# Gated linear-recurrence layer, three-group attention, and two gated feed-forward blocks

A Trainium2 kernel in raw Bass, and a series of changes to it. Each change is traced through the code, then its result is given.

Five engine programs run side by side and are ordered only by counting semaphores: SP loads, PE multiplies and transposes, ACT and DVE evacuate PSUM and do the pointwise work, and Pool takes the inverse square roots. The recurrence layer loops over `NGRP` = 4 groups of 256 channels and adds each group's output product into `x`. A feed-forward block of `NF` = 22 column blocks follows with two alternating buffers, then attention loops over `KT` = 8 head pairs, and a second feed-forward block ends the program. The eight PSUM banks are shared by the phases, so each bank's reader must be finished before PE writes that bank again.

## The inputs

The reference program's inputs, by name, type and shape:

~~~text
x: float32 [1, 256, 1024]
a_norm_g: float32 [1, 1024]
a_mu: float32 [1, 6, 1024]
a_w_r: float32 [1, 1024, 1024]
a_w_k: float32 [1, 1024, 1024]
a_w_v: float32 [1, 1024, 1024]
a_w0: float32 [1, 1024]
a_w1: float32 [1, 1024, 64]
a_w2: float32 [1, 64, 1024]
a_a0: float32 [1, 1024]
a_a1: float32 [1, 1024, 64]
a_a2: float32 [1, 64, 1024]
a_v0: float32 [0, 1024]
a_v1: float32 [0, 1024, 32]
a_v2: float32 [0, 32, 1024]
a_g1: float32 [1, 1024, 160]
a_g2: float32 [1, 160, 1024]
a_k_k: float32 [1, 1024]
a_k_a: float32 [1, 1024]
a_r_k: float32 [1, 16, 64]
a_lnx_g: float32 [1, 1024]
a_lnx_b: float32 [1, 1024]
a_w_o: float32 [1, 1024, 1024]
kv_norm_g: float32 [1024]
w_kv: float32 [1024, 6144]
k_norm_g: float32 [3, 64]
b_norm_g: float32 [1, 1024]
b_w_q: float32 [1, 1024, 3072]
b_q_norm_g: float32 [1, 3, 64]
b_w_o: float32 [1, 1024, 1024]
f_norm_g: float32 [2, 1024]
f_w_gu: float32 [2, 1024, 5632]
f_w_down: float32 [2, 2816, 1024]
~~~

## The kernel

This version passes the check below. Parts that the changes do not touch are left out, as marked.

~~~python
import math
import numpy as np
import concourse.bass as bass
from concourse import mybir
from contextlib import ExitStack
F32 = mybir.dt.float32
I32 = mybir.dt.int32
ALU = mybir.AluOpType
ACT = mybir.ActivationFunctionType
AX = mybir.AxisListType
P = 128
D, T = 1024, 256
KT, RT = D // P, T // P
HD, NH = 64, D // 64
LW, LG = 64, 160
FF = -(-8 * D // (3 * 256)) * 256
NF = FF // P
GROUPS = ((128, 1), (512, 4), (2048, 16))
NG = len(GROUPS)
QW = NG * D
KAPPA = math.exp(-0.5)
RMS_EPS, LNX_EPS = 1e-6, 64e-5
LEVELS = 7
NEG = -1e30
SCALE = HD ** -0.5
ROWS = ["mu0", "mu1", "mu2", "mu3", "mu4", "mu5", "w0", "a0", "k_k", "k_a", "r_k", "lnx_g", "lnx_b"]
NR = len(ROWS)
# ... lines 28 to 55 left out
CONSTS = constants()
CAT = {}
# ... lines 58 to 61 left out
NCONST = _at
def program(nc, ins, out):
    ctx = ExitStack()
    with ctx:
        def sb(name, shape, dt=F32):
            return ctx.enter_context(nc.sbuf_tensor(name, shape, dt))
        def sem(name):
            return ctx.enter_context(nc.semaphore(name))
# ... lines 70 to 82 left out
        def C(name):
            a, n = CAT[name]
            return cst[:, a:a + n]
        ident, halves = C("ident"), C("halves")
        class Carve:
            def __init__(self, at=0):
                self.at = at
            def take(self, size, pattern=None, **k):
                v = work[:, self.at:self.at + size]
                self.at += size
                assert self.at <= 25600, self.at
                return v.rearrange(pattern, **k) if pattern else v
        bank = [ctx.enter_context(nc.psum_tensor(f"bank{i}", [P, 512], F32)) for i in range(3)]
        wide = ctx.enter_context(nc.psum_tensor("wide", [P, 1024], F32))
        bank += [wide[:, 0:512], wide[:, 512:1024]]
        bank += [ctx.enter_context(nc.psum_tensor(f"bank{i}", [P, 512], F32)) for i in range(5, 8)]
        bank = [b[:, :] for b in bank]
        names = {}
        def S(name):
            if name not in names:
                names[name] = sem(name)
            return names[name]
# ... lines 105 to 107 left out
        M = work[:, 0:8 * 512].rearrange("p (u m t) -> p u m t", u=8, m=4)
# ... lines 109 to 161 left out
        NGRP = D // 256
# ... lines 163 to 200 left out
        def _(sp):
            sp.dma_start(x[:, :, :], ins["x"][0].rearrange("(r p) d -> p r d", p=P)).then_inc(s_x, 16)
            def load_gain(i, src):
                sp.dma_start(gain[:, i, :], src.partition_broadcast(P)).then_inc(s_gain[i], 16)
            load_gain(0, ins["a_norm_g"][0])
            sp.dma_start(cst[:, :], ins["const"]).then_inc(s_const, 16)
            for i in range(6):
                sp.dma_start(rows[i:i + 1, :], ins["a_mu"][0][i:i + 1, :]).then_inc(s_rows, 16)
# ... lines 209 to 216 left out
            def load_mix(it):
                for i, free in ((1, "pe_k"), (0, "pe_r"), (2, "pe_v")):
# ... lines 219 to 221 left out
                    sp.dma_start(wmix[:, i, :].rearrange("p (k n) -> p k n", k=KT),
                                 cols[i][:, :, bass.ds(c0, 256)]).then_inc(s_wm[i], 16)
                if it is not None:
                    sp.wait_ge(S("pe_z"), it * 2)
                    sp.wait_ge(S("pe_g"), it)
                c0 = 0 if it is None else it * 256
                sp.dma_start(w2s[:, :], ins["a_w2"][0][:, bass.ds(c0, 256)]).then_inc(s_l2, 16)
                sp.dma_start(a2s[:, :], ins["a_a2"][0][:, bass.ds(c0, 256)]).then_inc(s_l2, 16)
                sp.dma_start(g2s[:, 0, :], ins["a_g2"][0][0:P, bass.ds(c0, 256)]).then_inc(s_l2, 16)
                sp.dma_start(g2s[0:LG - P, 1, :], ins["a_g2"][0][P:LG, bass.ds(c0, 256)]).then_inc(s_l2, 16)
                if it is not None:
                    sp.wait_ge(S("pe_wo"), it * 4)
                sp.dma_start(wmix[:, 3, :].rearrange("p (n d) -> p n d", n=2),
                             wo_rows[0 if it is None else bass.ds(it, 1)] if it is None
                             else wo_rows[bass.ds(it, 1)].rearrange("a p n d -> p (a n) d")).then_inc(s_wm[3], 16)
            load_mix(None)
            with sp.Fori(1, NGRP) as it:
                load_mix(it)
            def load_ffn(layer, f, b, n, first):
                gu = ins["f_w_gu"][layer].rearrange("(k p) (m n) -> p m k n", p=P, m=2)
                if not first:
                    sp.wait_ge(S("pe_gu"), n[0])
                for m in range(2):
                    sp.dma_start(gus[b][:, :, m, :], gu[:, m, :, bass.ds(f * P, P)]).then_inc(s_gu[b], 16)
                if not first:
                    sp.wait_ge(S("pe_dn"), n[1])
                sp.dma_start(dns[b], ins["f_w_down"][layer][bass.ds(f * P, P), :]).then_inc(s_dn[b], 16)
            def ffn(layer):
                base = layer * NF
                for b in range(2):
                    load_ffn(layer, b, b, None, True)
                with sp.Fori(1, NF // 2) as i:
                    for b in range(2):
                        done = i * 2 + (base + b - 1)
                        load_ffn(layer, i * 2 + b, b, (done, done), False)
# ... lines 257 to 263 left out
            def load_qkv(p, first):
                for i, free in enumerate(("pe_pk", "pe_pq", "pe_pv")):
                    if not first:
                        sp.wait_ge(S(free), p * 2)
                    c0 = 0 if first else p * P
                    for g in range(NG):
                        sp.dma_start(wqkv[i][:, :, g, :], srcs[i][:, :, g, bass.ds(c0, P)]).then_inc(s_qkv[i], 16)
            sp.wait_ge(S("dve_ffn"), 1)
            for w, n in ((0, "k_norm_g"), (1, "b_q_norm_g")):
# ... lines 273 to 288 left out
        def _(pe):
            def mm(o, a, b, start=True, stop=True):
                return pe.matmul(o, a, b, start=start, stop=stop)
            def turn_rows(src, n0):
                for r in range(RT):
                    pe.wait_ge(S(src[1]), n0 + r + 1)
                    for j in range(2):
                        for q in range(4):
                            k = 4 * j + q
                            m = pe.transpose(bank[2 * r + j][:, q * P:(q + 1) * P], src[0][:, r, k * P:(k + 1) * P], ident)
                        m.then_inc(S("pe_turned"), 1)
            pe.wait_ge(s_const, 16)
            pe.wait_ge(s_rows, 16 * NR)
            for k in range(KT):
# ... lines 303 to 318 left out
                mm(bank[2][:, 0:T], g1s[:, k, 0:P], xs[2][:, k, :], k == 0, k == KT - 1)
            for k in range(KT):
                m = mm(bank[3][0:LG - P, 0:T], g1s[:, k, P:LG], xs[2][:, k, :], k == 0, k == KT - 1)
            m.then_inc(S("pe_lora"), 1)
            def project(b, i, src, name):
                for n in range(2):
                    for k in range(KT):
                        w = wmix[:, i, :].rearrange("p (k n) -> p k n", k=KT)[:, k, n * P:(n + 1) * P]
                        m = mm(bank[b][:, n * T:(n + 1) * T], w, src[:, k, :], k == 0, k == KT - 1)
                m.then_inc(S(name), 1)
            def unit(nn, h):
                return 2 * nn + h
            def group(it):
                pe.wait_ge(s_l2, it * 64 + 64)
                pe.wait_ge(S("act_lora"), 4)
                for n in range(2):
                    m = mm(bank[0][:, n * T:(n + 1) * T], w2s[:, n * P:(n + 1) * P], tw[0:LW, :])
                m.then_inc(S("pe_z"), 1)
                for n in range(2):
                    m = mm(bank[1][:, n * T:(n + 1) * T], a2s[:, n * P:(n + 1) * P], ta[0:LW, :])
                m.then_inc(S("pe_z"), 1)
                pe.wait_ge(s_wm[1], it * 16 + 16)
                pe.wait_ge(S("dve_mix"), 1)
                project(2, 1, xk, "pe_k")
                pe.wait_ge(s_wm[0], it * 16 + 16)
                pe.wait_ge(S("dve_mix"), 2)
                project(4, 0, xr, "pe_r")
                pe.wait_ge(S("act_sq"), it + 1)
                mm(bank[3], halves, sq.rearrange("p n t -> p (n t)")).then_inc(S("pe_ss"), 1)
                pe.wait_ge(s_wm[2], it * 16 + 16)
                pe.wait_ge(S("dve_mix"), 3)
# ... lines 350 to 367 left out
                for c in range(2):
                    for nn in range(2):
                        for h in range(2):
# ... lines 371 to 377 left out
                            m = mm(b[:, 256:512], kP[hp, nn, c * P:(c + 1) * P], rhs)
                            m.then_inc(S("pe_mats"), 1)
                pe.wait_ge(S("act_vn"), it + 1)
                pe.wait_ge(S("dve_mats"), it * 8 + 4)
# ... lines 382 to 410 left out
                def hcols(v, u):
                    return v[:, u * HD:(u + 1) * HD]
# ... lines 413 to 444 left out
                        m = mm(o, M[:, 4 + u, 1, :], UUs[:, 1, n, hh], False, h == 1)
                m.then_inc(S("pe_o"), 1)
                pe.wait_ge(S("dve_on"), it + 1)
                for n in range(2):
                    for c in range(2):
                        m = pe.transpose(bank[6][:, (2 * n + c) * P:(2 * n + c + 1) * P], on[:, c, n, :], ident)
                m.then_inc(S("pe_on"), 1)
                pe.wait_ge(S("dve_y"), it + 1)
                pe.wait_ge(s_wm[3], it * 16 + 16)
                for r in range(RT):
                    for j in range(2):
                        for n in range(2):
                            w = wmix[:, 3, :].rearrange("p (n d) -> p n d", n=2)[:, n, j * 512:(j + 1) * 512]
                            m = mm(bank[(0, 1, 2, 5)[2 * r + j]], yT[:, n, r * P:(r + 1) * P], w, n == 0, n == 1)
                        m.then_inc(S("pe_wo"), 1)
                pe.wait_ge(S("dve_xadd"), it * 4 + 4)
            with pe.Fori(0, NGRP) as it:
                group(it)
            def ffn(layer):
                base = layer * NF
                turn_rows((fhn, "dve_hn"), RT * (1 + layer))
                t0 = 2 + 2 * layer
                pe.wait_ge(S("act_turned"), (4, 6)[layer])
                pe.wait_ge(S("dve_turned"), (4, 6)[layer])
                def gate_up(f, b, n, done):
                    pe.wait_ge(s_gu[b], n * 32)
                    if done is not None:
                        pe.wait_ge(S("dve_act"), done)
                    for m_ in range(2):
                        for k in range(KT):
                            m = mm(bank[4 + b][:, m_ * T:(m_ + 1) * T], gus[b][:, k, m_, :], fhT[:, k, :], k == 0, k == KT - 1)
                    m.then_inc(S("pe_gu"), 1)
                def down(f, b, n, first=False, last=False):
                    pe.wait_ge(S("dve_act"), f + base + 1)
                    pe.wait_ge(s_dn[b], n * 16)
                    for r in range(RT):
                        for j in range(2):
                            m = mm(bank[2 * r + j], aT[:, b, r * P:(r + 1) * P], dns[b][:, j * 512:(j + 1) * 512], first, last)
                    m.then_inc(S("pe_dn"), 1)
                n0 = layer * (NF // 2)
                gate_up(0, 0, n0 + 1, None)
                gate_up(1, 1, n0 + 1, None)
                down(0, 0, n0 + 1, first=True)
                gate_up(2, 0, n0 + 2, base + 1)
                down(1, 1, n0 + 1)
                with pe.Fori(1, NF // 2 - 1) as i:
                    gate_up(2 * i + 1, 1, i + (n0 + 1), i * 2 + base)
                    down(2 * i, 0, i + (n0 + 1))
                    gate_up(2 * i + 2, 0, i + (n0 + 2), i * 2 + (base + 1))
                    down(2 * i + 1, 1, i + (n0 + 1))
                i = NF // 2 - 1
                gate_up(2 * i + 1, 1, n0 + i + 1, 2 * i + base)
                down(2 * i, 0, n0 + i + 1)
                down(2 * i + 1, 1, n0 + i + 1, last=True)
            ffn(0)
            pe.wait_ge(S("dve_ffn"), 1)
            turn_rows((ahn, "dve_ahn"), 0)
            for r in range(RT):
                pe.wait_ge(S("dve_ahn"), RT + r + 1)
                for j in range(2):
                    for q in range(4):
                        k = 4 * j + q
                        m = pe.transpose(bank[4 + 2 * r + j][:, q * P:(q + 1) * P], ahn2[:, r, k * P:(k + 1) * P], ident)
                    m.then_inc(S("pe_turned"), 1)
            pe.wait_ge(S("act_aturned"), 4)
            pe.wait_ge(S("dve_aturned"), 4)
            def heads(p):
                def proj(i, src, name):
                    for r in range(RT):
                        if i == 0:
                            pe.wait_ge(s_qkv[0], p * 48 + 48)
                        elif i == 1:
                            pe.wait_ge(S("dve_kn"), p * 4 + r + 1)
                            pe.wait_ge(s_qkv[1], p * 48 + 48)
                        else:
                            pe.wait_ge(S("dve_kn"), p * 4 + r + 3)
                            pe.wait_ge(s_qkv[2], p * 48 + 48)
                        for k in range(KT):
                            m = mm(bank[r][:, 0:384], src[:, k, r * P:(r + 1) * P],
                                   wqkv[i][:, k, :, :].rearrange("p g n -> p (g n)"), k == 0, k == KT - 1)
                        m.then_inc(S(name), 1)
                def turn_qk(w):
                    for r in range(RT):
                        pe.wait_ge(S("dve_kr"), p * 4 + 2 * w + r + 1)
                        if w == 1:
                            pe.wait_ge(S("act_qkT"), p * 4 + r + 1)
                        for g in range(NG):
                            m = pe.transpose(bank[5 + r][:, g * P:(g + 1) * P], akr[:, r, g * P:(g + 1) * P], ident)
                        m.then_inc(S("pe_qkT"), 1)
                proj(0, khT, "pe_pk")
                proj(1, qhT, "pe_pq")
                turn_qk(0)
                proj(2, khT, "pe_pv")
                turn_qk(1)
                def score(i):
                    h, r = i // 2, i % 2
                    if i >= 2:
                        pe.wait_ge(S("dve_sm"), p * 4 + i - 1)
                    hp = slice(h * HD, (h + 1) * HD)
                    w = (r + 1) * P
                    for g in range(NG):
                        o = bank[2][:, g * P:(g + 1) * P] if r == 0 else wide[:, g * T:(g + 1) * T]
                        m = mm(o, qTt[hp, g, r * P:(r + 1) * P], kTt[hp, g, 0:w])
                    m.then_inc(S("pe_s"), 1)
                def turn_p(i):
                    h, r = i // 2, i % 2
                    pe.wait_ge(S("act_p"), p * 4 + i + 1)
                    if i > 0:
                        pe.wait_ge(S("act_pT"), p * 4 + i)
                    n = NG * (r + 1)
                    for j in range(n):
                        b = bank[5 + j // 4]
                        m = pe.transpose(b[:, j % 4 * P:(j % 4 + 1) * P], pr[:, i % 2, j * P:(j + 1) * P], ident)
                    m.then_inc(S("pe_pT"), 1)
                def values(i):
                    h, r = i // 2, i % 2
                    pe.wait_ge(S("act_pT"), p * 4 + i + 1)
                    n = NG * (r + 1)
                    for j in range(n):
                        g, s = j // (r + 1), j % (r + 1)
                        m = mm(bank[7][:, i * HD:(i + 1) * HD], pT[:, i % 2, j * P:(j + 1) * P],
                               Vs[:, s, g * P + h * HD:g * P + (h + 1) * HD], j == 0, j == n - 1)
                    if i == 3:
                        m.then_inc(S("pe_o2"), 1)
                pe.wait_ge(S("act_qkT"), p * 4 + 4)
                pe.wait_ge(S("act_Vs"), p * 2 + 2)
                score(0)
                score(1)
                score(2)
                turn_p(0)
                score(3)
                values(0)
                turn_p(1)
                values(1)
                turn_p(2)
                values(2)
                turn_p(3)
                values(3)
                pe.wait_ge(S("act_ao"), p * 4 + 4)
                for r in range(RT):
                    m = pe.transpose(bank[7][:, 256 + r * P:256 + (r + 1) * P], ao[:, r, :], ident)
                m.then_inc(S("pe_oT"), 1)
            with pe.Fori(0, KT) as p:
                heads(p)
            pe.wait_ge(s_wo, 16)
            pe.wait_ge(S("act_oT"), KT)
            for r in range(RT):
                for j in range(2):
                    for k in range(KT):
                        m = mm(bank[2 * r + j], oT[:, k, r * P:(r + 1) * P], wo_v[:, k, j * 512:(j + 1) * 512], k == 0, k == KT - 1)
                    m.then_inc(S("pe_awo"), 1)
            ffn(1)
        @block.scalar
        def _(act):
            def A(o, i, f, **k):
                return act.activation(o, i, f, **k)
            def squares(n):
                for r in range(RT):
                    if n or r:
                        act.wait_ge(S("act_ss"), n * RT + r)
                    A(work[:, 25600 - 1024:25600], x[:, r, :], ACT.Square, accum_out=small[:, r:r + 1]).then_inc(S("act_ss"), 1)
            act.wait_ge(s_x, 16)
            squares(0)
            def turned(dst, b0, n0, done):
                for r in range(RT):
                    act.wait_ge(S("pe_turned"), n0 + 2 * r + 2)
                    A(dst[:, 4:8, r * P:(r + 1) * P], bank[b0 + 2 * r + 1].rearrange("p (q t) -> p q t", q=4), ACT.Copy).then_inc(S(done), 1)
            turned(hT, 0, 0, "act_turned")
            act.wait_ge(S("pe_lora"), 1)
            A(tw[0:LW, :], bank[0][0:LW, 0:T], ACT.Tanh).then_inc(S("act_lora"), 1)
            act.wait_ge(S("pe_lora"), 2)
            A(ta[0:LW, :], bank[1][0:LW, 0:T], ACT.Copy).then_inc(S("act_lora"), 1)
            act.wait_ge(S("pe_lora"), 3)
            A(tg[:, 0, :], bank[2][:, 0:T], ACT.Sigmoid).then_inc(S("act_lora"), 1)
            A(tg[0:LG - P, 1, :], bank[3][0:LG - P, 0:T], ACT.Sigmoid).then_inc(S("act_lora"), 1)
            def pgc(n, name):
                i = ROWS.index(name)
                return pg[:, n, i:i + 1]
            def group(it):
                act.wait_ge(S("dve_pg"), it + 1)
                act.wait_ge(S("pe_z"), it * 2 + 1)
                for n in range(2):
                    m = A(sz[:, n, :], bank[0][:, n * T:(n + 1) * T], ACT.Sigmoid, bias=pgc(n, "w0"))
                m.then_inc(S("act_sz"), 1)
                act.wait_ge(S("pe_z"), it * 2 + 2)
                for n in range(2):
                    m = A(sa[:, n, :], bank[1][:, n * T:(n + 1) * T], ACT.Sigmoid, bias=pgc(n, "a0"))
                m.then_inc(S("act_sa"), 1)
                act.wait_ge(S("pe_k"), it + 1)
                for n in range(2):
                    A(kkr[:, n, :], bank[2][:, n * T:(n + 1) * T], ACT.Copy, scale=pgc(n, "k_k"))
                    m = A(sq[:, n, :], bank[2][:, n * T:(n + 1) * T], ACT.Square, scale=pgc(n, "k_k"))
                m.then_inc(S("act_sq"), 1)
                act.wait_ge(S("dve_G"), it + 1)
                A(E1[:, :, :], Gc[:, :, :], ACT.Exp, scale=-KAPPA).then_inc(S("act_E"), 1)
                A(En.rearrange("p (q t) -> p q t", q=4), Gc[:, :, 1:129], ACT.Exp, scale=KAPPA).then_inc(S("act_E"), 1)
                A(gsm[:, 2:4], gsm[:, 0:2], ACT.Exp, scale=-KAPPA).then_inc(S("act_E"), 1)
                act.wait_ge(S("dve_ssm"), it + 1)
                A(nrm, rn, ACT.Sqrt).then_inc(S("act_nrm"), 1)
                act.wait_ge(S("pe_v"), it + 1)
                A(vT, bank[5], ACT.Copy).then_inc(S("act_v"), 1)
                act.wait_ge(S("pe_g"), it + 1)
                A(gT, bank[6], ACT.Copy).then_inc(S("act_g"), 1)
                act.wait_ge(S("pe_tv"), it + 1)
                A(Vn.rearrange("p c n i -> p (c n i)"), bank[0], ACT.Copy).then_inc(S("act_vn"), 1)
                act.wait_ge(S("pe_tk"), it + 1)
                A(kPn.rearrange("p n i -> p (n i)"), bank[1][:, 0:256], ACT.Copy)
                A(bPn.rearrange("p n i -> p (n i)"), bank[1][:, 256:512], ACT.Copy).then_inc(S("act_kn"), 1)
                act.wait_ge(S("pe_z0"), it + 1)
                A(Zs, bank[6][:, 0:256], ACT.Copy).then_inc(S("act_z"), 1)
                for l in range(LEVELS - 1):
                    for q in range(2):
                        act.wait_ge(S("pe_T"), it * 12 + 2 * l + q + 1)
                        A(Ts[:, 4 * q:4 * q + 4, :], bank[4 + q].rearrange("p (u t) -> p u t", u=4), ACT.Copy).then_inc(S("act_T"), 1)
                for c in range(2):
                    if c == 1:
                        act.wait_ge(S("pe_z1"), it + 1)
                        A(Zs, bank[4][:, 0:256], ACT.Copy).then_inc(S("act_z"), 1)
                    act.wait_ge(S("pe_uu"), it * 2 + c + 1)
                    A(UUs[:, c, :, :].rearrange("p n i -> p (n i)"), bank[(1, 5)[c]][:, 0:256], ACT.Copy).then_inc(S("act_uu"), 1)
                act.wait_ge(S("dve_oc"), it + 1)
                A(osq, oc, ACT.Square).then_inc(S("act_osq"), 1)
            with act.Fori(0, NGRP) as it:
                group(it)
            def ffn(layer):
                base = layer * NF
                act.wait_ge(S("dve_xadd") if layer == 0 else S("dve_awo"), 4 * NGRP if layer == 0 else 4)
                squares((1, 3)[layer])
                turned(fhT, 0, (4, 16)[layer], "act_turned")
                with act.Fori(0, NF // 2) as i:
                    for b in range(2):
                        act.wait_ge(S("pe_gu"), i * 2 + (base + b + 1))
                        A(sg[:, b, :], bank[4 + b][:, 0:T], ACT.Silu).then_inc(S("act_sg"), 1)
            ffn(0)
            act.wait_ge(S("dve_ffn"), 1)
            squares(2)
            turned(khT, 0, 8, "act_aturned")
            turned(qhT, 4, 12, "act_aturned")
            def heads(p):
                for w in range(2):
                    for r in range(RT):
                        act.wait_ge(S("pe_pk" if w == 0 else "pe_pq"), p * 2 + r + 1)
                        A(asq, bank[r][:, 0:384], ACT.Square).then_inc(S("act_asq"), 1)
                        act.wait_ge(S("dve_ass"), p * 4 + 2 * w + r + 1)
                for r in range(RT):
                    act.wait_ge(S("pe_qkT"), p * 4 + r + 1)
                    A(kTt[:, :, r * P:(r + 1) * P], bank[5 + r][:, 0:384].rearrange("p (g t) -> p g t", g=3), ACT.Copy).then_inc(S("act_qkT"), 1)
                for r in range(RT):
                    act.wait_ge(S("pe_pv"), p * 2 + r + 1)
                    A(Vs[:, r, :], bank[r][:, 0:384], ACT.Copy).then_inc(S("act_Vs"), 1)
                for r in range(RT):
                    act.wait_ge(S("pe_qkT"), p * 4 + r + 3)
                    A(qTt[:, :, r * P:(r + 1) * P], bank[5 + r][:, 0:384].rearrange("p (g t) -> p g t", g=3), ACT.Copy).then_inc(S("act_qkT"), 1)
                def probs(i):
                    r = i % 2
                    n = NG * (r + 1) * P
                    act.wait_ge(S("dve_nm"), p * 4 + i + 1)
                    A(pr[:, i % 2, 0:n], pr[:, i % 2, 0:n], ACT.Exp, bias=asm[:, 4 + i:5 + i], scale=SCALE,
                      accum_out=asm[:, 8 + i:9 + i]).then_inc(S("act_p"), 1)
                def copy_pT(i):
                    r = i % 2
                    act.wait_ge(S("pe_pT"), p * 4 + i + 1)
                    n = NG * (r + 1) * P
                    m = A(pT[:, i % 2, 0:min(n, 512)], bank[5][:, 0:min(n, 512)], ACT.Copy)
                    if n > 512:
                        m = A(pT[:, i % 2, 512:n], bank[6][:, 0:n - 512], ACT.Copy)
                    m.then_inc(S("act_pT"), 1)
                probs(0)
                probs(1)
                copy_pT(0)
                probs(2)
                copy_pT(1)
                probs(3)
                copy_pT(2)
                copy_pT(3)
                act.wait_ge(S("pe_o2"), p + 1)
                act.wait_ge(S("dve_rden"), p + 1)
                for i in range(4):
                    h, r = i // 2, i % 2
                    A(ao[:, r, h * HD:(h + 1) * HD], bank[7][:, i * HD:(i + 1) * HD], ACT.Copy,
                      scale=asm[:, 12 + i:13 + i]).then_inc(S("act_ao"), 1)
                act.wait_ge(S("pe_oT"), p + 1)
                A(oT[:, bass.ds(p, 1), :].rearrange("p k t -> p (k t)"), bank[7][:, 256:512], ACT.Copy).then_inc(S("act_oT"), 1)
            with act.Fori(0, KT) as p:
                heads(p)
            ffn(1)
        @block.vector
        def _(dve):
            def tt(o, a, b, op):
                return dve.tensor_tensor(o, a, b, op)
            def stt(o, a, s, b, op0, op1):
                return dve.scalar_tensor_tensor(o, a, s, b, op0, op1)
            chain = S("dve_step")
            steps = [0]
            def then(m, it=None, n=0):
                m.then_inc(chain, 1)
            class Seq:
                def __init__(self, base=0):
                    self.n = base
                    self.per = 0
                    self.it = None
                def start(self, it, per):
                    self.it, self.per, self.k = it, per, 0
                def mark(self, m):
                    m.then_inc(chain, 1)
                    if self.it is None:
                        self.n += 1
                    else:
                        self.k += 1
                def sync(self):
                    if self.it is None:
                        dve.wait_ge(chain, self.n)
                    else:
                        dve.wait_ge(chain, self.it * self.per + (self.n + self.k))
                def end(self, count):
                    assert self.k == self.per, (self.k, self.per)
                    self.n += count * self.per
                    self.it = None
            q = Seq()
            def step(m):
                q.mark(m)
                q.sync()
            step(dve.memset(onec[:, :], 1.0))
            dve.memset(mhalf[:, :], -0.5).then_inc(S("dve_mhalf"), 1)
            dve.wait_ge(s_const, 16)
            tri_f = C("tri").rearrange("p (m t) -> p m t", m=4)
            step(dve.tensor_copy(trib[:, :, :], tri_f))
            def rstd(n, outs, name, first_gain):
                for r in range(RT):
                    dve.wait_ge(S("act_ss"), n * RT + r + 1)
                dve.tensor_scalar(small[:, 2:4], small[:, 0:2], 1.0 / D, RMS_EPS, ALU.mult, ALU.add).then_inc(S("dve_ms"), 1)
                dve.wait_ge(S("pool_rs"), n + 1)
                for o, gi in outs:
                    dve.wait_ge(s_gain[gi], first_gain[gi])
                    for r in range(RT):
                        stt(o[:, r, :], x[:, r, :], small[:, 4 + r:5 + r], gain[:, gi, :], ALU.mult, ALU.mult).then_inc(S(name), 1)
            def turned(dst, b0, n0, done):
                for r in range(RT):
                    dve.wait_ge(S("pe_turned"), n0 + 2 * r + 1)
                    dve.tensor_copy(dst[:, 0:4, r * P:(r + 1) * P], bank[b0 + 2 * r].rearrange("p (q t) -> p q t", q=4)).then_inc(S(done), 1)
# ... lines 785 to 803 left out
            def pgc(n, name):
                i = ROWS.index(name)
                return pg[:, n, i:i + 1]
            def v4(a):
                return a.rearrange("p (q t) -> p q t", q=4)
            def v8(a):
                return a.rearrange("p (u i) -> p u i", u=8)
            def flat(a):
                return a.rearrange("p n t -> p (n t)")
            def group(it):
                if True:
                    q.mark(dve.tensor_copy(pg[:, :, 0:NR], par[:, bass.ds(it * 2, 2), :]))
                    dve.tensor_copy(pg[:, :, NR:NR + 1].rearrange("p n o -> p (n o)"), omk[:, bass.ds(it * 2, 2)]).then_inc(S("dve_pg"), 1)
                    q.sync()
                    dve.wait_ge(S("dve_pg"), it + 1)
# ... lines 819 to 825 left out
                g1 = Gs.rearrange("p (n c) t -> p n c t", n=2)
                tt(gsm[:, 0:2], g0[:, :, 0, 128], g1[:, :, 1, 64], ALU.add).then_inc(S("dve_G"), 1)
                dve.wait_ge(S("act_sa"), it + 1)
                for n in range(2):
# ... lines 830 to 840 left out
                arf = ar.rearrange("p n c m t -> p (n c) m t")
                tt(arf[:, :, 1, :], v4(bank[4]), E1[:, :, 1:129], ALU.mult)
                dve.wait_ge(S("pe_ss"), it + 1)
                dve.tensor_scalar(rn, bank[3], 1e-24, None, ALU.max).then_inc(S("dve_ssm"), 1)
                dve.wait_ge(S("act_nrm"), it + 1)
                step(dve.reciprocal(rn, nrm))
                step(tt(kn, flat(kkr), rn, ALU.mult))
                q.mark(tt(bb, kn, flat(sa), ALU.mult))
                stt(arf[:, :, 0, :], v4(kn), -1.0, E1[:, :, 0:128], ALU.mult, ALU.mult)
                q.sync()
                tt(flat(bP), bb, En, ALU.mult).then_inc(S("dve_scaled"), 1)
                dve.wait_ge(S("pe_bonus"), it + 1)
                dve.wait_ge(S("act_v"), it + 1)
                tt(bv, bank[7], vT, ALU.mult)
                for u in range(8):
                    dve.wait_ge(S("pe_mats"), it * 8 + (u + 1))
                    dve.memset(gsm[:, 48 + u:49 + u], 0.0)
                    dve.copy_predicated(M[:, u, :, :], trib[:, :, :], bank[2 + u % 4].rearrange("p (m t) -> p m t", m=4)).then_inc(S("dve_mats"), 1)
                idb = ident.rearrange("p (o t) -> p o t", o=1).broadcast_to([P, 4, P])
                for l in range(LEVELS):
                    for h in range(2):
                        dve.wait_ge(S("pe_X"), it * 14 + 2 * l + h + 1)
                        tt(Xs[:, 4 * h:4 * h + 4, :], bank[h].rearrange("p (u t) -> p u t", u=4),
                           levels[:, l:l + 1, :].broadcast_to([P, 4, P]), ALU.mult).then_inc(S("dve_X"), 1)
                    for h in range(2):
                        dve.wait_ge(S("pe_U"), it * 14 + 2 * l + h + 1)
                        tt(Us[:, 4 * h:4 * h + 4, :], bank[2 + h].rearrange("p (u t) -> p u t", u=4),
                           idb if l == 0 else Us[:, 4 * h:4 * h + 4, :], ALU.add).then_inc(S("dve_U"), 1)
                dve.wait_ge(S("pe_S"), it + 1)
                for n in range(2):
                    m = stt(St[:, n, :], bank[2][:, n * P:(n + 1) * P], gsm[:, 2 + n:3 + n], halves, ALU.mult, ALU.mult)
                m.then_inc(S("dve_S"), 1)
                dve.wait_ge(S("pe_o"), it + 1)
                step(dve.tensor_reduce(gsm[:, 8:16], v8(bank[3]), AX.X, ALU.add))
                step(dve.tensor_scalar(gsm[:, 16:24], gsm[:, 8:16], 1.0 / HD, None, ALU.mult))
                mu = gsm[:, 16:24].rearrange("p (u o) -> p u o", o=1).broadcast_to([P, 8, HD])
                tt(v8(oc), v8(bank[3]), mu, ALU.subtract).then_inc(S("dve_oc"), 1)
                dve.wait_ge(S("act_osq"), it + 1)
                step(dve.tensor_reduce(gsm[:, 24:32], v8(osq), AX.X, ALU.add))
                dve.tensor_scalar(gsm[:, 32:40], gsm[:, 24:32], 1.0 / HD, LNX_EPS, ALU.mult, ALU.add).then_inc(S("dve_var"), 1)
                dve.wait_ge(S("pool_ors"), it + 1)
                rs = gsm[:, 40:48].rearrange("p (u o) -> p u o", o=1).broadcast_to([P, 8, HD])
                tt(v8(on.rearrange("p c n i -> p (c n i)")), v8(oc), rs, ALU.mult).then_inc(S("dve_on"), 1)
                dve.wait_ge(S("pe_on"), it + 1)
# ... lines 885 to 890 left out
                for i in range(4):
                    dve.wait_ge(S("pe_wo"), it * 4 + i + 1)
                    xv_ = x[:, i // 2, (i % 2) * 512:(i % 2 + 1) * 512]
                    tt(xv_, bank[(0, 1, 2, 5)[i]], xv_, ALU.add).then_inc(S("dve_xadd"), 1)
            PER = 13
            with dve.Fori(0, NGRP) as it:
                q.start(it, PER)
                group(it)
            q.end(NGRP)
            def ffn(layer):
                base = layer * NF
                rstd((1, 3)[layer], [(fhn, (1, 0)[layer])], "dve_hn", ((16, 16), (48, 32))[layer])
                turned(fhT, 0, (4, 16)[layer], "dve_turned")
                with dve.Fori(0, NF // 2) as i:
                    for b in range(2):
                        dve.wait_ge(S("act_sg"), i * 2 + (base + b + 1))
                        tt(aT[:, b, :], sg[:, b, :], bank[4 + b][:, T:2 * T], ALU.mult).then_inc(S("dve_act"), 1)
                dve.wait_ge(S("pe_dn"), base + NF)
                for i in range(4):
                    xv_ = x[:, i // 2, (i % 2) * 512:(i % 2 + 1) * 512]
                    m = tt(xv_, bank[i], xv_, ALU.add)
                m.then_inc(S("dve_ffn"), 1)
# ... lines 913 to 927 left out
            def heads(p):
                for w in range(2):
                    for r in range(RT):
                        j = 2 * w + r
                        bk = bank[r][:, 0:384]
                        dve.wait_ge(S("act_asq"), p * 4 + j + 1)
                        dve.tensor_reduce(asm[:, 16:22], asq.rearrange("p (g d) -> p g d", g=6), AX.X, ALU.add).then_inc(S("dve_ass"), 1)
                        dve.wait_ge(S("dve_ass"), p * 4 + j + 1)
                        dve.tensor_scalar(asm[:, 24:30], asm[:, 16:22], 1.0 / HD, RMS_EPS, ALU.mult, ALU.add).then_inc(S("dve_av"), 1)
                        dve.wait_ge(S("pool_ars"), p * 4 + j + 1)
                        rs = asm[:, 32:38].rearrange("p (g o) -> p g o", o=1).broadcast_to([P, 6, HD])
                        tt(akn.rearrange("p g h d -> p (g h) d"), bk.rearrange("p (g d) -> p g d", g=6), rs, ALU.mult).then_inc(S("dve_kn"), 1)
                        dve.wait_ge(S("dve_kn"), p * 4 + j + 1)
                        cosb = rot[:, w, 0, r, :, :].rearrange("p g (o d) -> p g o d", o=1).broadcast_to([P, NG, 2, HD])
                        q.mark(tt(am1[:, :, :, :], akn[:, :, :, :], cosb, ALU.mult))
                        for a, b in ((0, 32), (32, 0)):
                            sinb = rot[:, w, 1, r, :, a:a + 32].rearrange("p g (o d) -> p g o d", o=1).broadcast_to([P, NG, 2, 32])
                            m = tt(am2[:, :, :, a:a + 32], akn[:, :, :, b:b + 32], sinb, ALU.mult)
                        step(m)
                        if w == 1:
                            dve.wait_ge(S("pe_qkT"), p * 4 + r + 1)
                        tt(akr[:, r, :], am1.rearrange("p g h d -> p (g h d)"), am2.rearrange("p g h d -> p (g h d)"), ALU.add).then_inc(S("dve_kr"), 1)
                for i in range(4):
                    r = i % 2
                    n = NG * (r + 1) * P
                    dve.wait_ge(S("pe_s"), p * 4 + i + 1)
                    if i >= 2:
                        dve.wait_ge(S("pe_pT"), p * 4 + i - 1)
                    dve.memset(asm[:, 48 + i:49 + i], 0.0)
                    src = bank[2][:, 0:n] if r == 0 else wide[:, 0:n]
                    dve.tensor_tensor_reduce(pr[:, i % 2, 0:n], src, C(f"mask{r}"), 1.0, 3.0 * NEG, ALU.add, ALU.max,
                                             asm[:, i:i + 1]).then_inc(S("dve_sm"), 1)
                    dve.wait_ge(S("dve_sm"), p * 4 + i + 1)
                    dve.tensor_scalar(asm[:, 4 + i:5 + i], asm[:, i:i + 1], -SCALE, None, ALU.mult).then_inc(S("dve_nm"), 1)
                dve.wait_ge(S("act_p"), p * 4 + 4)
                dve.reciprocal(asm[:, 12:16], asm[:, 8:12]).then_inc(S("dve_rden"), 1)
            with dve.Fori(0, KT) as p:
                q.start(p, 8)
                heads(p)
            q.end(KT)
            for i in range(4):
                dve.wait_ge(S("pe_awo"), i + 1)
                xv_ = x[:, i // 2, (i % 2) * 512:(i % 2 + 1) * 512]
                tt(xv_, bank[i], xv_, ALU.add).then_inc(S("dve_awo"), 1)
            ffn(1)
        @block.gpsimd
        def _(pool):
            pool.wait_ge(S("dve_mhalf"), 1)
            def root(dst, src, n):
                return pool.tensor_tensor(dst, src, mhalf[:, 0:n], ALU.pow)
            def norm_root(n):
                pool.wait_ge(S("dve_ms"), n + 1)
                root(small[:, 4:6], small[:, 2:4], 2).then_inc(S("pool_rs"), 1)
            norm_root(0)
            with pool.Fori(0, NGRP) as it:
                pool.wait_ge(S("dve_var"), it + 1)
                root(gsm[:, 40:48], gsm[:, 32:40], 8).then_inc(S("pool_ors"), 1)
            norm_root(1)
            norm_root(2)
            with pool.Fori(0, KT) as p:
                for j in range(4):
                    pool.wait_ge(S("dve_av"), p * 4 + j + 1)
                    root(asm[:, 32:38], asm[:, 24:30], 6).then_inc(S("pool_ars"), 1)
            norm_root(3)
INS = ["x", "a_norm_g", "a_mu", "a_w_r", "a_w_k", "a_w_v", "a_w0", "a_w1", "a_w2", "a_a0", "a_a1", "a_a2",
       "a_g1", "a_g2", "a_k_k", "a_k_a", "a_r_k", "a_lnx_g", "a_lnx_b", "a_w_o", "kv_norm_g", "w_kv", "k_norm_g",
       "b_norm_g", "b_w_q", "b_q_norm_g", "b_w_o", "f_norm_g", "f_w_gu", "f_w_down"]
def kernel(**inputs):
# ... lines 996 to 1000 left out
    for name in INS + ["const"]:
        a = table if name == "const" else np.ascontiguousarray(inputs[name])
        arrays[f"in_{name}"] = a
        args[name] = nc.dram_tensor(f"in_{name}", a.shape, mybir.dt.from_np(a.dtype), kind="ExternalInput").ap()
    out = nc.dram_tensor("out", (1, T, D), F32, kind="ExternalOutput").ap()
# ... lines 1006 to 1009 left out
~~~

## The check

Each version is built for the chip and then run in the instruction-level simulator with its race detector on. The run must end, and the outputs must be finite and agree with the reference within bounds. A version can fail by a data race (a PSUM bank conflict among them), a semaphore race, a deadlock, NaN or inf, wrong values, a read of memory that it has not written, or a refusal by the build. The simulator fills memory that was never written with NaN and refuses most reads of bytes that still belong to an earlier tile.

## Change 1, to the kernel above

~~~diff
--- before.py
+++ after.py
@@ -331,6 +331,7 @@
             def group(it):
                 pe.wait_ge(s_l2, it * 64 + 64)
                 pe.wait_ge(S("act_lora"), 4)
+                pe.wait_ge(S("dve_xadd"), it * 4)
                 for n in range(2):
                     m = mm(bank[0][:, n * T:(n + 1) * T], w2s[:, n * P:(n + 1) * P], tw[0:LW, :])
                 m.then_inc(S("pe_z"), 1)
@@ -457,7 +458,6 @@
                             w = wmix[:, 3, :].rearrange("p (n d) -> p n d", n=2)[:, n, j * 512:(j + 1) * 512]
                             m = mm(bank[(0, 1, 2, 5)[2 * r + j]], yT[:, n, r * P:(r + 1) * P], w, n == 0, n == 1)
                         m.then_inc(S("pe_wo"), 1)
-                pe.wait_ge(S("dve_xadd"), it * 4 + 4)
             with pe.Fori(0, NGRP) as it:
                 group(it)
             def ffn(layer):
@@ -512,6 +512,7 @@
                 def proj(i, src, name):
                     for r in range(RT):
                         if i == 0:
+                            pe.wait_ge(S("act_Vs"), p * 2)
                             pe.wait_ge(s_qkv[0], p * 48 + 48)
                         elif i == 1:
                             pe.wait_ge(S("dve_kn"), p * 4 + r + 1)
@@ -582,7 +583,7 @@
                 values(3)
                 pe.wait_ge(S("act_ao"), p * 4 + 4)
                 for r in range(RT):
-                    m = pe.transpose(bank[7][:, 256 + r * P:256 + (r + 1) * P], ao[:, r, :], ident)
+                    m = pe.transpose(bank[5][:, r * P:(r + 1) * P], ao[:, r, :], ident)
                 m.then_inc(S("pe_oT"), 1)
             with pe.Fori(0, KT) as p:
                 heads(p)
@@ -724,7 +725,7 @@
                     A(ao[:, r, h * HD:(h + 1) * HD], bank[7][:, i * HD:(i + 1) * HD], ACT.Copy,
                       scale=asm[:, 12 + i:13 + i]).then_inc(S("act_ao"), 1)
                 act.wait_ge(S("pe_oT"), p + 1)
-                A(oT[:, bass.ds(p, 1), :].rearrange("p k t -> p (k t)"), bank[7][:, 256:512], ACT.Copy).then_inc(S("act_oT"), 1)
+                A(oT[:, bass.ds(p, 1), :].rearrange("p k t -> p (k t)"), bank[5][:, 0:T], ACT.Copy).then_inc(S("act_oT"), 1)
             with act.Fori(0, KT) as p:
                 heads(p)
             ffn(1)
~~~

The wait on `dve_xadd` moves from the end of PE's `group` to its start, `proj(0)` gains a wait on `act_Vs`, and the `ao` transposes with the `oT` copy move from `bank[7]` to `bank[5]`. Two things are to be checked: whether `turn_qk(0)` of the next `heads` overwrites `bank[5]` only after the `oT` copy, and whether the last group's `dve_xadd` reads precede `turn_rows` in `ffn(0)`.

PE ends `heads(p)` with two `ao` transposes into columns 0 to 255 of `bank[5]`, and ACT, after `pe_oT` reaches `p + 1`, copies `bank[5][:, 0:T]`, the same 256 columns. Before that, `values(3)` has waited for `act_pT`, so `copy_pT(3)` has left the bank. In the next trip `turn_qk(0)` waits for `dve_kr`, which DVE raises only after `act_asq` from ACT's first `Square` of that trip. This `Square` is queued behind the copy, and the Trainium skill's page "PSUM — Partial Sum Buffer" gives ScalarE a strict FIFO queue. The overwrite follows the read. The new `act_Vs` count `p * 2` was already awaited before `score(0)` one trip earlier, so it blocks nothing.

In the loop PE waits for `dve_xadd` at 0, 4, 8 and 12. ACT's `ffn(0)` waits for `4 * NGRP`, 16, before `squares(1)`. `rstd` needs those two `act_ss` counts before it writes `fhn` and raises `dve_hn`, and `turn_rows` waits for `dve_hn` at 3 and 4. All sixteen additions precede its transposes.

Verdict: it passes the check.

Result: the version passed the check.

## Change 2, to the kernel above

~~~diff
--- before.py
+++ after.py
@@ -457,7 +457,6 @@
                             w = wmix[:, 3, :].rearrange("p (n d) -> p n d", n=2)[:, n, j * 512:(j + 1) * 512]
                             m = mm(bank[(0, 1, 2, 5)[2 * r + j]], yT[:, n, r * P:(r + 1) * P], w, n == 0, n == 1)
                         m.then_inc(S("pe_wo"), 1)
-                pe.wait_ge(S("dve_xadd"), it * 4 + 4)
             with pe.Fori(0, NGRP) as it:
                 group(it)
             def ffn(layer):
~~~

The change removes PE's wait on `dve_xadd` at the end of `group`, leaving the rest of the loop as it was. Two things are to be checked: whether the next group's `w2s` and `a2s` products reach `bank[0]` and `bank[1]` only after DVE's additions into `x` have read them, and whether `turn_rows` in `ffn(0)` starts only after the last group's additions.

At the end of a group PE writes four output products into banks 0, 1, 2 and 5 and raises `pe_wo` after each. DVE's addition `i` waits for `it * 4 + i + 1` of `pe_wo`, reads its bank and raises `dve_xadd`. PE then enters the next group, where the lines before the first product wait for `s_l2` and for `act_lora` at 4. The `w2s` load behind `s_l2` is guarded by `pe_z` and `pe_g`, PE's own counts, and `act_lora` reached 4 before the loop. Neither carries news of these additions.

So the first addition may be reading `bank[0]` after one `pe_wo` count while PE, three output products later, writes `w2s` results into `bank[0]`. The Trainium skill's page "PSUM — Partial Sum Buffer" makes two engines on one bank and quadrant a collision. `bank[1]` and `a2s` stand the same way, later in both queues.

`turn_rows` is safe: its `dve_hn` counts follow `act_ss` at 3 and 4, which ACT raises only after `dve_xadd` reaches 16. The unordered pair at `bank[0]` remains a data race.

Verdict: it fails with a data race.

Result: the version failed with a data race.

~~~text
PsumBankConflict: PSUM bank conflict (core 0): DVE READ(bank0) and the earlier PE WRITE(bank0) both use PSUM bank 0, partitions 0-31, and nothing orders them: the earlier instruction is PE instruction #352 and engine DVE is only synchronized with PE instructions through #344. Two engines may not access one 2048-byte PSUM bank within the same 32-partition quadrant at the same time, reads included and whether or not their bytes overlap (here partitions 0-127 on PE and 0-127 on DVE): the bank is one single-ported RAM per partition and the hardware does not arbitrate. On trn2 the NEFF runs to completion and NRT reports TRAINIUM_NC_ERROR_TYPE_PSUM_COLLISION (NRT_EXEC_COMPLETED_WITH_ERR, code 1004), a colliding read can return corrupted data and a colliding Activation or DVE write is mostly dropped; measured for every pairing of a PE write, an Activation read or write and a DVE read or write in one block, clean across quadrants and across banks. Order the two with a semaphore wait, or put them on different banks. (neuron-cc's scheduler fences such pairs, in a pass concourse does not run; Tile serializes the accesses to each PSUM bank.)
[cut]
~~~

## Change 3, to the kernel above

~~~diff
--- before.py
+++ after.py
@@ -512,6 +512,7 @@
                 def proj(i, src, name):
                     for r in range(RT):
                         if i == 0:
+                            pe.wait_ge(S("act_Vs"), p * 2)
                             pe.wait_ge(s_qkv[0], p * 48 + 48)
                         elif i == 1:
                             pe.wait_ge(S("dve_kn"), p * 4 + r + 1)
@@ -582,7 +583,7 @@
                 values(3)
                 pe.wait_ge(S("act_ao"), p * 4 + 4)
                 for r in range(RT):
-                    m = pe.transpose(bank[7][:, 256 + r * P:256 + (r + 1) * P], ao[:, r, :], ident)
+                    m = pe.transpose(bank[5][:, r * P:(r + 1) * P], ao[:, r, :], ident)
                 m.then_inc(S("pe_oT"), 1)
             with pe.Fori(0, KT) as p:
                 heads(p)
~~~

PE's transposes of `ao` now write `bank[5]` instead of the upper half of `bank[7]`, and `proj(0)` first waits for `act_Vs` to reach `p * 2`. Two things are to be checked: whether the transposes overwrite `bank[5]` only after `copy_pT(3)` has read it, and whether ACT's copy into `oT` reads the columns that the transposes wrote.

`copy_pT(3)` has `n` = 768, so it reads all of `bank[5]` and then 256 columns of `bank[6]`, and raises `act_pT` on the second copy. PE's `values(3)` waits for `p * 4 + i + 1`, the fourth count of the trip, and the `ao` transposes also wait for all four `act_ao` counts, which ACT issues behind `copy_pT(3)` in its FIFO queue. The overwrite of `bank[5]` is ordered.

The transposes now fill columns 0 to 255 of `bank[5]` and raise `pe_oT`. ACT wakes on that count and executes the unchanged copy, whose source is `bank[7][:, 256:512]`. In `heads`, `values` writes `bank[7]` only in columns 0 to 255. The upper half was last written before the loop, when `ahn2` was transposed into `bank[4 + 2 * r + j]` with `r` = 1, `j` = 1 and `q` = 2 and 3.

Every one of the eight trips therefore stores the same finite blocks of the normalised query input in `oT`. The product with `wo_v` is added to `x` without any attention result, so the output is wrong.

Verdict: it gives wrong values.

Result: the version gave wrong values.

~~~text
output 0 (1, 256, 1024): relative error 1.153e+00 (under 2e-2 is asked for); farthest at (0, 201, 716): -35.84051513671875 for 28.168460845947266
~~~

## Change 4, on top of change 1

~~~diff
--- before.py
+++ after.py
@@ -529,6 +529,8 @@
                         pe.wait_ge(S("dve_kr"), p * 4 + 2 * w + r + 1)
                         if w == 1:
                             pe.wait_ge(S("act_qkT"), p * 4 + r + 1)
+                        else:
+                            pe.wait_ge(S("act_oT"), p)
                         for g in range(NG):
                             m = pe.transpose(bank[5 + r][:, g * P:(g + 1) * P], akr[:, r, g * P:(g + 1) * P], ident)
                         m.then_inc(S("pe_qkT"), 1)
~~~

Before its transposes into `bank[5 + r]`, `turn_qk(0)` now also waits for `act_oT` to reach `p`. Two things are to be checked: whether `act_oT` can reach `p` without ACT needing anything PE issues after that wait, and whether every read of `bank[5]` by the previous iteration's `oT` copy finishes before `turn_qk(0)` writes it.

ACT raises `act_oT` once per trip, on the copy into `oT`. The count `p` comes from the copy of trip `p - 1`, whose own wait is `pe_oT` at `p` as counted over the finished trips. PE raises that with the last transpose of `heads(p - 1)`, before it starts `heads(p)`. For that count ACT needs nothing that PE issues behind the new wait. The products of `proj(0)` and `proj(1)` stand ahead of it, and the `Square` instructions they feed come after the copy in ACT's program. At `p` = 0 the threshold is 0, so the first trip passes at once.

The copy is one activation reading `bank[5][:, 0:T]`, and the increment of `act_oT` sits on that same instruction, so it fires when the read is complete. With the wait met, `turn_qk(0)` writes `bank[5]` for `r` = 0 behind it. For `r` = 1 the target is `bank[6]`, last read by `copy_pT(3)`, whose `act_pT` count `values(3)` had awaited. Both banks are free when they are written.

Verdict: it passes the check.

Result: the version passed the check.

## Change 5, on top of change 4

~~~diff
--- before.py
+++ after.py
@@ -672,7 +672,7 @@
             def ffn(layer):
                 base = layer * NF
                 act.wait_ge(S("dve_xadd") if layer == 0 else S("dve_awo"), 4 * NGRP if layer == 0 else 4)
-                squares((1, 3)[layer])
+                squares(1)
                 turned(fhT, 0, (4, 16)[layer], "act_turned")
                 with act.Fori(0, NF // 2) as i:
                     for b in range(2):
~~~

ACT's `ffn` now calls `squares(1)` for both layers, where layer 1 formerly called `squares(3)`, so the `act_ss` thresholds in that call change. Two things are to be checked: whether `rstd(3)` still sees `act_ss` reach its counts only after both sums in `small` are written, and whether each `Square` in layer 1 writes the shared `work` scratch only after the preceding one has completed.

`squares(0)`, `squares(1)` and `squares(2)` raise `act_ss` twice each, so it stands at 6 when layer 1 begins. The two `Square` instructions of that layer still add one each, whatever `n` is. DVE's `rstd` with `n` = 3 waits for 7 and then 8, and 8 needs both increments, so `small[:, 0:2]` is complete when it is read. That place holds.

Inside `squares`, the line `act.wait_ge(S("act_ss"), n * RT + r)` now gives 2 and 3 in layer 1. Both had been reached by the end of layer 0. The first `Square` is still ordered behind earlier ones, since ACT first waits for `dve_awo`, which follows `pe_awo` and `act_oT`. The second has only its threshold of 3, already met at 6, while the completion of the first would be count 7. Both write columns 24576 to 25599 of `work`, so the second write starts with nothing behind the first.

The sums go to different columns of `small`, so the clash is on the scratch alone. The race detector still counts two unordered writes to `work` as a data race.

Verdict: it fails with a data race.

Result: the version failed with a data race.

~~~text
RaceCondition: Single-core race (core 0)
WRITE(work) without proper synchronization with prior op WRITE(work) which is Activation instruction #377, but this WRITE is only synchronized with Activation instructions through #376.
Prior Instruction I-1690 : ACT Activation wait:S[act_ss]>=2 out=[dt.float32@work_set+24576:[[25600, 128], [1, 1024]], dt.float32@small_set:[[64, 128], [1, 1]]] in=[dt.float32@x_set:[[2048, 128], [1, 1024]], 0, 1, 0] func=ActivationFunctionType.Square  update:S[act_ss]++1
Current Instruction I-1692 : ACT Activation wait:S[act_ss]>=3 out=[dt.float32@work_set+24576:[[25600, 128], [1, 1024]], dt.float32@small_set+1:[[64, 128], [1, 1]]] in=[dt.float32@x_set+1024:[[2048, 128], [1, 1024]], 0, 1, 0] func=ActivationFunctionType.Square  update:S[act_ss]++1
~~~

## Change 6, to the kernel above

~~~diff
--- before.py
+++ after.py
@@ -854,7 +854,7 @@
                 tt(bv, bank[7], vT, ALU.mult)
                 for u in range(8):
                     dve.wait_ge(S("pe_mats"), it * 8 + (u + 1))
-                    dve.memset(gsm[:, 48 + u:49 + u], 0.0)
+                    dve.memset(gsm[:, 63:64], 0.0)
                     dve.copy_predicated(M[:, u, :, :], trib[:, :, :], bank[2 + u % 4].rearrange("p (m t) -> p m t", m=4)).then_inc(S("dve_mats"), 1)
                 idb = ident.rearrange("p (o t) -> p o t", o=1).broadcast_to([P, 4, P])
                 for l in range(LEVELS):
@@ -953,7 +953,7 @@
                     dve.wait_ge(S("pe_s"), p * 4 + i + 1)
                     if i >= 2:
                         dve.wait_ge(S("pe_pT"), p * 4 + i - 1)
-                    dve.memset(asm[:, 48 + i:49 + i], 0.0)
+                    dve.memset(asm[:, 63:64], 0.0)
                     src = bank[2][:, 0:n] if r == 0 else wide[:, 0:n]
                     dve.tensor_tensor_reduce(pr[:, i % 2, 0:n], src, C(f"mask{r}"), 1.0, 3.0 * NEG, ALU.add, ALU.max,
                                              asm[:, i:i + 1]).then_inc(S("dve_sm"), 1)
~~~

The `memset` instructions before `copy_predicated` and `tensor_tensor_reduce` now all write one column, `gsm[:, 63:64]` or `asm[:, 63:64]`, instead of a column per iteration. Two things are to be checked: whether each `memset` of `gsm[:, 63:64]` is ordered behind the completed previous one by a semaphore wait, and whether the `dve_sm` waits order those of `asm[:, 63:64]` likewise.

In the loop over `u` each trip is a wait on `pe_mats`, a `memset` and a `copy_predicated`. The `memset` of unit 0 and that of unit 1 now write the same column, `gsm[:, 63:64]`. The `memset` carries no increment; the `copy_predicated` behind it raises `dve_mats`, but DVE does not wait for that count in this loop. What stands before the second `memset` is `pe_mats`, which counts PE's products. Units 0 and 1 use `bank[2]` and `bank[3]`, so unit 1's count speaks of another bank and not of DVE's completed write. The two writes have no semaphore wait that orders them. Both store 0.0, so a chip would hold the same bytes either way, but the race detector fails an unordered pair of writes.

The column in `asm` is different. After `memset` and `tensor_tensor_reduce`, DVE waits for `dve_sm` at `p * 4 + i + 1`, the reduction's own increment. DVE's queue is strict FIFO, so the `memset` ahead of it is covered before the next one. The data race is on `gsm`.

Verdict: it fails with a data race.

Result: the version failed with a data race.

~~~text
RaceCondition: Single-core race (core 0)
WRITE(gsm) without proper synchronization with prior op WRITE(gsm) which is DVE instruction #85, but this WRITE is only synchronized with DVE instructions through #83.
Prior Instruction I-1881 : DVE Memset wait:S[pe_mats]>=R[DVE_tmp_1878] out=[dt.float32@gsm_set+63:[[64, 128], [1, 1]]] mode=Const constant=0 
Current Instruction I-1886 : DVE Memset wait:S[pe_mats]>=R[DVE_tmp_1883] out=[dt.float32@gsm_set+63:[[64, 128], [1, 1]]] mode=Const constant=0 
~~~
